# A change to a kernel

A Trainium2 kernel in raw Bass. Each change is traced through the code before it is run; then its result is given, and at the end why.

## The inputs

From the reference program:

~~~python
D_MODEL = 1024
BATCH = 1
SEQ = 256
DEPTH = 1
SSD_EXPAND = 2
D_INNER = SSD_EXPAND * D_MODEL
SSD_HEAD_DIM = 64
SSD_HEADS = D_INNER // SSD_HEAD_DIM
SSD_GROUPS = 8
SSD_STATE = 128
SSD_CONV = 5
SSD_CHUNK = 128
CONV_DIM = D_INNER + 2 * SSD_GROUPS * SSD_STATE
ATTN_HEAD_DIM = 64
ATTN_Q_HEADS = D_MODEL // ATTN_HEAD_DIM
ATTN_KV_HEADS = 4
ATTN_WIDTH = ATTN_Q_HEADS * ATTN_HEAD_DIM
KV_WIDTH = ATTN_KV_HEADS * ATTN_HEAD_DIM
WINDOW = 128
BLOCK = 128
N_BUCKETS = 32
MAX_DISTANCE = 128
D_FF = 4 * D_MODEL
EPS = 1e-6
IN_SPLITS = (D_INNER, CONV_DIM, 2 * SSD_HEADS, ATTN_WIDTH, KV_WIDTH, KV_WIDTH, 2 * D_MODEL)
N_IN = sum(IN_SPLITS)
GRID_W = 64
N_HEADS = 8
HEAD_DIM = 64
ATTN_WIDTH_2 = N_HEADS * HEAD_DIM
CONV_WIDTH = D_MODEL // 2
CONV_K = 3
WIN_ROWS_MAX = 8
WIN_COLS = 16
Q_COL_BLOCK = 16
KEY_COL_SPAN = 32
D_FF_2 = 4 * D_MODEL
NEG_INF = -1e30
PROJ_SPLITS = [ATTN_WIDTH_2, ATTN_WIDTH_2, ATTN_WIDTH_2, CONV_WIDTH, CONV_WIDTH, CONV_WIDTH, D_MODEL]
def setup_inputs(seed=0):
    out = dict(first_inputs(seed))
    for name, value in second_inputs(seed + 1).items():
        if name != "x":
            out[name + "_2"] = value
    return out
def setup_inputs(seed=0):
    import zlib
    import numpy as np
    out = dict(_drawn_inputs(seed))
    spreads = {}
    factors = {'attn_sink': 8.0,
     'norm1_g_2': 4.884,
     'q_norm_g_2': 64.0,
     'k_norm_g_2': 64.0,
     'norm2_g_2': 35.408,
     'rpb_2': 8.0}
    for name, (base, spread) in spreads.items():
        noise = np.random.default_rng([zlib.crc32(name.encode()), seed]).standard_normal(out[name].shape)
        drawn = base * np.exp(spread * noise) if base else spread * noise
        out[name] = __import__('jax').numpy.asarray(drawn.astype(out[name].dtype))
    for name, factor in factors.items():
        out[name] = (out[name] * factor).astype(out[name].dtype)
    return out
~~~

## The kernel

This version passes the check below. Parts that the changes do not touch are left out, as marked.

~~~python
import math
from contextlib import ExitStack
import concourse.bass as bass
from concourse import mybir
F32 = mybir.dt.float32
F32R = mybir.dt.float32r
I32 = mybir.dt.int32
ALU = mybir.AluOpType
ACT = mybir.ActivationFunctionType
AX_X = mybir.AxisListType.X
P = 128
TOK = 256
RT = TOK // P
D = 1024
EPS = 1e-6
NEG = -1e30
D_INNER = 2048
HEADS = 32
GROUPS = 8
PER_GROUP = HEADS // GROUPS
GW = D_INNER // GROUPS
# ... lines 22 to 33 left out
RPB_ROWS, RPB_COLS = 15, 31
GRID_W = 64
# ... lines 36 to 38 left out
AHEAD = 2
# ... lines 40 to 48 left out
S_GATE = 31
S_AO = 39
S_SO = 43
S_WO = 51
S_MI = 55
S_MO = 71
S_Q2 = 87
# ... lines 56 to 66 left out
SLOTS = 147
# ... lines 68 to 72 left out
PARAM_AT = {}
# ... lines 74 to 92 left out
    for name, first, form, count in STRETCHES:
        assert first == len(table)
        before = sum(row[0] == name for row in table)
# ... lines 96 to 104 left out
def build(nc, w_stream, w_dt, x_in, params_in, table_in, onehot_in, gate_bias_in, post_in, rpb_in,
# ... lines 106 to 108 left out
    with ctx:
        base = (nc.sbuf_base + 31) // 32 * 32
        def at(name, shape, offset, dt=F32):
            return nc.alloc_sbuf_tensor_at(name, shape, dt, offset=base + offset)
# ... lines 113 to 120 left out
        def param(name):
            first, width = PARAM_AT[name]
# ... lines 123 to 125 left out
        tri = param("tri").rearrange("p (m k) -> p m k", m=4)
# ... lines 127 to 162 left out
        bc = at("bc", [P, 16, TOK], 116736)
# ... lines 164 to 169 left out
        zg_half = [at(f"zg{i}", [P, RT, D], home) for i, home in enumerate((167776, 175968))]
        def xtok(rows, first, count):
            return xtok_half[first // D][:, rows, first % D:first % D + count]
        def zg(rows, first, count):
            return zg_half[first // D][:, rows, first % D:first % D + count]
        all_rows = slice(0, RT)
# ... lines 176 to 184 left out
        prob_t1 = [at(f"prob_t1_{i}", [P, RT, 4, P], 124928 + 4096 * i) for i in range(2)]
        onehot = at("onehot", [33, REL_W], 133120)
        table = at("table", [33, Q_HEADS], 135168)
        rel_row = at("rel_row", [Q_HEADS, REL_W], 137216)
# ... lines 189 to 195 stand in the diff
        adt_wide = at("adt_wide", [P, 4, 4, HEADS], 175968)
        ndt_wide = at("ndt_wide", [P, 4, 4, HEADS], 184160)
        cum_hi = at("cum_hi", [P, 4, P], 178016, F32R)
        cum_lo = at("cum_lo", [P, 4, P], 180064)
        cum_sign = at("cum_sign", [P, 4, P], 182112)
        cum = at("cum", [P, 4, P], 198496)
        cum_l = [at("cum_l0", [P, 2, PER_GROUP, P], 194400, F32R), at("cum_l1", [P, 2, PER_GROUP, P], 202592, F32R)]
        cum_s = [at("cum_s0", [P, 4, P], 206688, F32R), at("cum_s1", [P, 4, P], 155712, F32R)]
        state = at("state", [P, 2, GW], 208736)
        x_state = at("x_state", [P, 2, GW], 210784)
# ... lines 206 to 230 left out
        ps = ctx.enter_context(nc.psum_tensor("ps", [P, 8, 512], F32))
        def sem(name):
            return ctx.enter_context(nc.semaphore(name))
        landed = [sem(f"piece_landed{i}") for i in range(RAW_RING)]
        hi_ready, lo_ready, piece_done = sem("hi_ready"), sem("lo_ready"), sem("piece_done")
        half_landed, half_lo = sem("half_landed"), sem("half_lo")
        quarter_hi = [sem(f"quarter_hi{i}") for i in range(2)]
        warm_ready = sem("warm_ready")
        filled = [sem(f"bank_filled{b}") for b in range(8)]
        drained = [sem(f"bank_drained{b}") for b in range(8)]
        act_chain, dve_chain = sem("act_chain"), sem("dve_chain")
        x_landed = [sem(f"x_landed{r}") for r in range(RT)]
        first_params_landed, params_landed, rel_landed = (
            sem("first_params_landed"), sem("params_landed"), sem("rel_landed"))
        row_one, rel_saved, bias1_landed = sem("row_one"), sem("rel_saved"), sem("bias1_landed")
        pads_zero, a_ready = sem("pads_zero"), sem("a_ready")
        ssq_ready, meansq_ready, root_ready = sem("ssq_ready"), sem("meansq_ready"), sem("root_ready")
        hn_ready, turned_hi, x_ready = sem("hn_ready"), sem("turned_hi"), sem("x_ready")
        tile_hi = sem("tile_hi")
        dt_neg, dt_exp, adt_ready, state_scaled = sem("dt_neg"), sem("dt_exp"), sem("adt_ready"), sem("state_scaled")
        negmax_ready, exp_ready, prob_ready, ot_hi_ready = (
# ... lines 252 to 257 stand in the diff
        adt_wide_ready, cum_hi_ready, tables_ready, cum_s_ready = (
            sem("adt_wide_ready"), sem("cum_hi_ready"), sem("tables_ready"), sem("cum_s_ready"))
        gated, gsq_ready, gmean_ready, groot_ready, y_normed = (
            sem("gated"), sem("gsq_ready"), sem("gmean_ready"), sem("groot_ready"), sem("y_normed"))
        gate_bias_landed, gate_bias_second, gate_bias_rest, gate_ready = (
            sem("gate_bias_landed"), sem("gate_bias_second"), sem("gate_bias_rest"), sem("gate_ready"))
        mixed_ready, post_landed = sem("mixed_ready"), sem("post_landed")
        lows_out, square_ready, ff_hi_ready, ff_ready = (
            sem("lows_out"), sem("square_ready"), sem("ff_hi_ready"), sem("ff_ready"))
        bias2_landed, bias2_masked = sem("bias2_landed"), sem("bias2_masked")
        hsum_ready, hmean_ready, hroot_ready, qk_normed = (
            sem("hsum_ready"), sem("hmean_ready"), sem("hroot_ready"), sem("qk_normed"))
        tap2_ready, conv2_ready, co_hi_ready, co_ready = (
            sem("tap2_ready"), sem("conv2_ready"), sem("co_hi_ready"), sem("co_ready"))
        scale_ready, wide_ready = sem("scale_ready"), sem("wide_ready")
        out_saved = sem("out_saved")
        uses, fills, where = [0] * 8, [0] * 8, {}
        def ready(eng, key):
            eng.wait_ge(*where[key][2])
        def emptied(eng, key):
            eng.wait_ge(drained[where[key][0]], where[key][1] + 1)
        def drain_of(key):
            return drained[where[key][0]], 1
# ... lines 281 to 284 left out
        def _(pe):
# ... lines 286 to 309 left out
            def stream_hi_first(s):
                name, form, chunk, part, opens, closes = slots[s]
                hi, lo = w_hi[s % SPLIT_RING], w_lo[s % SPLIT_RING]
                turned_first, key = hi_first[name]
                if form == "wide":
# ... lines 315 to 334 left out
                    for i in range(4):
# ... lines 336 to 339 left out
                        if closes and i < 3:
                            ins.then_inc(*fill_of((name, chunk, i)))
# ... lines 342 to 397 left out
            def stream_q2(s):
                bank0 = 2 * pair[0]
                first_turned = 20
                for r in range(RT):
                    claim(("q2", 0, r), bank0 + r)
                    tokens = slice(r * P, r * P + P)
# ... lines 404 to 464 left out
            def stream_wide(s):
                name, form, chunk, part, opens, closes = slots[s]
# ... lines 467 to 494 left out
            def stream(s, between=None):
                name, form, chunk, part, opens, closes = slots[s]
# ... lines 497 to 681 left out
            def conv_turn(c):
                pe.wait_ge(conv_silu, c + 1)
# ... lines 684 to 698 left out
            def ssd_diagonal(g):
                claim(("y", g), 4)
                pe.wait_ge(decay_scaled, 2 * (g + 1))
                for c in range(RT):
                    for h in range(PER_GROUP):
                        o = c * GW + h * HD
                        f = g * GW + h * HD
                        ins = pe.matmul(ps[:, 4, o:o + HD], decay[g % 2][c][:, h, :], xtok(c, f, HD),
                                        start=True, stop=True)
                ins.then_inc(*fill_of(("y", g)))
            def ssd_states(g):
                claim(("state", g), 7)
                pe.wait_ge(x_state_ready, 2 * (g + 1))
                for i in range(RT):
                    ins = pe.matmul(ps[:, 7, i * GW:i * GW + GW], btok[:, 1 - i, g * P:g * P + P],
                                    x_state[:, i, :], start=True, stop=True)
                ins.then_inc(*fill_of(("state", g)))
            def ssd_decay(g, c):
                pe.wait_ge(cum_s_ready, g + 1)
                for d in range(2):
                    key = ("decay", g, c, d)
                    claim(key, 5 + d)
                    pe.matmul(ps[:, 5 + d, :], cum_s[g % 2][:, 2 * c + d, :], cum_l[c][:, d, :, :],
# ... lines 722 to 732 stand in the diff
                claim("cum", 6)
                pe.wait_ge(adt_wide_ready, 1)
                for u in range(4):
                    pe.matmul(ps[:, 6, u * P:u * P + P], adt_wide[:, u].rearrange("p q h -> p (q h)"),
                              tri[:, u % 2], start=True, stop=False)
# ... lines 738 to 740 left out
            def ssd_cb(g):
                claim(("cb", g), 7)
                for c in range(RT):
                    ins = pe.matmul(ps[:, 7, c * P:c * P + P], bc[:, g, c * P:c * P + P],
                                    bc[:, 8 + g, c * P:c * P + P], start=True, stop=True)
                ins.then_inc(*fill_of(("cb", g)))
            def ssd_across(g):
                emptied(pe, ("state", g))
                claim(("off", g), 7)
                for i in range(RT):
                    ins = pe.matmul(ps[:, 7, i * GW:i * GW + GW], bc[:, 8 + g, i * P:i * P + P],
                                    state[:, i, :], start=True, stop=True)
                ins.then_inc(*fill_of(("off", g)))
            def slot_middle(s):
                if 0 <= s - 10 < 8:
                    values1(s - 10)
                if 0 <= s - 97 < 4:
                    values2(s - 97)
                if s in TURN_AT:
# ... lines 760 to 766 stand in the diff
                    ssd_diagonal(s - 29)
                    ssd_across(s - 29)
            turn_between = {"mo": lambda: norm2_turn(0), "wo2": lambda: norm_turn(3, row_and_half)}
            pe.wait_ge(warm_ready, 1)
# ... lines 771 to 774 left out
            for s in range(SLOTS):
                name, form, chunk, part, opens, closes = slots[s]
# ... lines 777 to 828 left out
                if 0 <= s - 27 < GROUPS:
                    if s == 27:
                        pe.wait_ge(conv_silu, 8)
# ... lines 832 to 898 left out
        def _(act):
            chain = [0]
            def link(ins):
                chain[0] += 1
                ins.then_inc(act_chain, 1)
                act.wait_ge(act_chain, chain[0])
            def split_hi(s):
# ... lines 906 to 910 left out
                act.activation(split_home(s)[0][:, 0:width(s)], raw[s % RAW_RING][:, 0:width(s)],
                               ACT.Copy).then_inc(hi_ready, 1)
# ... lines 913 to 934 left out
            def mix_hi(j):
                for q in range(4):
                    ready(act, (f"mix{j}", q))
                    act.activation(ht_hi[:, 2 * q:2 * q + 2, :],
                                   ps[:, bank((f"mix{j}", q)), :].rearrange("p (a b) -> p a b", a=2),
                                   ACT.Copy).then_inc(turned_hi, 1)
# ... lines 941 to 955 left out
            def norm2_hi(r):
                for k in range(2):
                    ready(act, ("norm2", r, k))
                    for i in range(4):
                        f = 4 * k + i
                        ins = act.activation(ht_hi[:, f, r * P:r * P + P],
                                             ps[:, bank(("norm2", r, k)), i * P:i * P + P],
                                             ACT.Copy, scale=gain[:, 2, f:f + 1])
                    ins.then_inc(turned_hi, 1)
            def exps(a, logit, first, sink):
                act.wait_ge(negmax_ready, first + a + 1)
                k = a % 2
                for h in range(4):
                    ins = act.activation(logit[k][:, h, :], logit[k][:, h, :], ACT.Exp,
                                         bias=soft[:, k, 1, h:h + 1], accum_out=soft[:, k, 3, h:h + 1])
                if sink:
                    ins = act.activation(soft[:, k, 4, :], soft[:, k, 2, :], ACT.Exp)
                ins.then_inc(exp_ready, 1)
# ... lines 974 to 981 stand in the diff
                               ACT.Exp).then_inc(*drain_of(key))
            def values_hi(a):
                r, tile = a // 4, 2 * (a % 4)
                ready(act, ("a1o", a))
                act.activation(ot_hi[:, tile:tile + 2, r * P:r * P + P],
                               ps[:, 7, 0:2 * P].rearrange("p (h i) -> p h i", h=2),
                               ACT.Copy).then_inc(ot_hi_ready, 1)
            def conv_active(c):
# ... lines 990 to 992 left out
                dest = acc_of(c)[:, :, :] if c < 4 else bc[:, 4 * (c - 4):4 * (c - 4) + 4, :]
                act.activation(dest, acc_of(c)[:, :, :], ACT.Silu).then_inc(conv_silu, 1)
            def prob_out(name, a, half, prob_t):
                key = (name + "p", a, half)
                ready(act, key)
                act.activation(prob_t[a % 2][:, :, 2 * half:2 * half + 2, :],
                               ps[:, 6 + half, :].rearrange("p (j h i) -> p j h i", j=2, h=2),
                               ACT.Copy).then_inc(*drain_of(key))
            def feed_forward(name, c):
                first = 8 * (name == "mi2") + c
                for half in range(2):
                    b = 4 * (c % 2) + 2 * half
                    ready(act, (name, c, 2 * half)), ready(act, (name, c, 2 * half + 1))
                    if c or name == "mi2":
                        act.wait_ge(ff_ready, 2 * first - 1 + half)
                    act.activation(ff_sum[half][:, :, :], ps[:, b:b + 2, TOK:2 * TOK],
                                   ACT.Copy).then_inc(lows_out, 1)
                for half in range(2):
                    act.wait_ge(square_ready, 2 * first + half + 1)
                    act.activation(ff_hi[:, 4 * c + 2 * half:4 * c + 2 * half + 2, :], ff_sum[half][:, :, :],
                                   ACT.Copy).then_inc(ff_hi_ready, 1)
# ... lines 1014 to 1025 left out
            for j in range(4):
                turned_hi_gain("norm0", j, ht_hi, lambda f: gain[:, 0, f:f + 1])
                if j == 0:
                    act.wait_ge(half_landed, 16)
                    act.activation(w_hi[0][:, 512:1024], raw[0][:, 512:1024], ACT.Copy).then_inc(quarter_hi[1], 1)
                    act.wait_ge(landed[0], 16)
                    act.activation(w_hi[0][:, 1024:], raw[0][:, 1024:], ACT.Copy).then_inc(hi_ready, 1)
            split_hi(1)
            for s in range(SLOTS):
                if 0 <= s - 28 < GROUPS:
                    g = s - 28
                    key = ("cb", g)
                    ready(act, key)
                    if g:
# ... lines 1040 to 1052 stand in the diff
                    act.activation(rel_row[:, :], ps[0:Q_HEADS, 4, :], ACT.Copy).then_inc(*drain_of("rel"))
                if s == 1:
                    act.wait_ge(params_landed, 16)
                    act.activation(a_pos[:, :], param("a_log"), ACT.Exp).then_inc(a_ready, 1)
                if name == "q" and closes:
                    for half in range(2):
                        ready(act, ("q", chunk, half))
                        f = 4 * chunk + 2 * half
                        act.activation(q_t[:, f:f + 2, ::-1],
                                       ps[:, bank(("q", chunk, half)), :].rearrange("p (a b) -> p a b", a=2),
                                       ACT.Copy, scale=HD ** -0.5).then_inc(*drain_of(("q", chunk, half)))
                if name == "kv" and closes:
                    for half, dest in enumerate((k_t, v_tok)):
                        ready(act, ("kv", 0, half))
                        act.activation(dest[:, :, :],
                                       ps[:, bank(("kv", 0, half)), :].rearrange("p (a b) -> p a b", a=2),
                                       ACT.Copy).then_inc(*drain_of(("kv", 0, half)))
                if s == S_DT + 1:
                    act.wait_ge(dt_neg, 1)
                    act.activation(dtw[:, 2], dtw[:, 1], ACT.Exp).then_inc(dt_exp, 1)
                if 0 <= s - 10 < 8:
                    values_hi(s - 10)
                if s in TURN_AT:
# ... lines 1076 to 1081 left out
                    act.activation(dest, ps[:, 4, :], ACT.Copy).then_inc(*drain_of(("turn", c, 0)))
                for c in SILU_AT.get(s, ()):
                    conv_active(c)
                if s == 9:
                    ready(act, "sums")
                    act.activation(sums[:, :, :], ps[:, 7, 0:4 * HEADS].rearrange("p (a b) -> p a b", a=4),
                                   ACT.Exp).then_inc(*drain_of("sums"))
                if 0 <= s - 8 < 8:
                    exps(s - 8, logit1, 0, True)
                if name == "xbc" and closes:
# ... lines 1092 to 1099 left out
                    for half in range(2):
                        key = ("xbc", c, half)
                        ready(act, key)
                        act.activation(conv_in[k][:, 2 * half:2 * half + 2, PAD:PAD + TOK],
                                       ps[:, bank(key), :].rearrange("p (a b) -> p a b", a=2),
                                       ACT.Copy).then_inc(*drain_of(key))
# ... lines 1106 to 1114 left out
                if s == 16:
                    conv_active(0), conv_active(1)
                    emptied(act, ("z", 0, 0)), emptied(act, ("z", 0, 1))
                    act.activation(zg(all_rows, 0, 512), zg(all_rows, 0, 512), ACT.Silu).then_inc(z_first_silu, 1)
                if s == 18:
# ... lines 1120 to 1125 stand in the diff
                    for c in range(RT):
                        if g or c:
# ... lines 1128 to 1146 stand in the diff
                    act.wait_ge(gmean_ready, 1)
                    act.activation(gstat[:, 2, :], gstat[:, 1, :], ACT.Sqrt).then_inc(groot_ready, 1)
                if s == S_GATE + 7:
                    for c in range(4):
# ... lines 1151 to 1158 left out
                if s == S_MI - 1:
                    act.preload_act_table(ACT.Sqrt)
# ... lines 1161 to 1180 left out
                if name in ("q2", "k2") and closes:
# ... lines 1182 to 1184 left out
                    for r in range(RT):
# ... lines 1186 to 1192 left out
                        act.activation(ff_tmp[0][:, :], ps[:, bank(key), :],
                                       ACT.Square, scale=scale).then_inc(*drain_of(key))
# ... lines 1195 to 1197 left out
                if name == "v2" and closes:
                    for r in range(RT):
                        ready(act, ("v2", 0, r))
                        act.activation(v2[:, r, :], ps[:, bank(("v2", 0, r)), :],
                                       ACT.Copy, scale=row_scale[:, 0, r:r + 1]).then_inc(*drain_of(("v2", 0, r)))
                if s == 93:
                    for j in range(4):
                        key = ("qk", j)
                        ready(act, key)
                        act.activation(qk2_t[:, 2 * j:2 * j + 2, ::-1 if j < 2 else 1],
                                       ps[:, bank(key), :].rearrange("p (a b) -> p a b", a=2),
                                       ACT.Copy, scale=qk_gain[:, j // 2:j // 2 + 1]).then_inc(*drain_of(key))
                if 0 <= s - 95 < 4:
                    exps(s - 95, logit2, 8, False)
                if 0 <= s - 97 < 4:
# ... lines 1213 to 1215 left out
                    act.activation(o2_hi[:, 2 * g:2 * g + 2, r * P:r * P + P],
                                   ps[:, 7, 0:2 * P].rearrange("p (h i) -> p h i", h=2),
                                   ACT.Copy).then_inc(ot_hi_ready, 1)
# ... lines 1219 to 1226 left out
                if s == S_CH2 + 4:
                    act.wait_ge(conv2_ready, 1)
                    act.activation(co_hi[:, :, :], acc2[:, :, :], ACT.Copy).then_inc(co_hi_ready, 1)
                if name == "g2" and closes:
                    for r in range(RT):
# ... lines 1232 to 1236 left out
                        act.activation(gates2[:, r, chunk * 512:chunk * 512 + 512], ps[:, bank(key), :],
                                       ACT.Sigmoid, scale=row_scale[:, 0, r:r + 1]).then_inc(*drain_of(key))
# ... lines 1239 to 1249 left out
        def _(dve):
            chain = [0]
            def link(ins):
                chain[0] += 1
                ins.then_inc(dve_chain, 1)
                dve.wait_ge(dve_chain, chain[0])
            def split_lo(s):
                dve.wait_ge(hi_ready, s + 1)
                hi, lo = split_home(s)
                dve.tensor_tensor(lo[:, 0:width(s)], raw[s % RAW_RING][:, 0:width(s)], hi[:, 0:width(s)].bitcast(F32),
                                  ALU.subtract).then_inc(lo_ready, 1)
# ... lines 1261 to 1365 left out
            def softmax_sink(a):
                k, r, u = a % 2, a // 4, a % 4
                sink, at0 = param("sink"), P * (1 - r)
# ... lines 1369 to 1386 left out
            def softmax_max(name, a, logit, bias):
# ... lines 1388 to 1390 left out
                for half in range(2):
                    key = (name + "s", a, half)
                    ready(dve, key)
                    dve.scalar_tensor_tensor(logit[k][:, 2 * half:2 * half + 2, :],
                                             ps[:, 4 + half, :].rearrange("p (h j) -> p h j", h=2),
                                             HD ** -0.5, bias(half), ALU.mult,
                                             ALU.add).then_inc(*drain_of(key))
# ... lines 1398 to 1400 left out
            def values_lo(a):
                r, tiles = a // 4, slice(2 * (a % 4), 2 * (a % 4) + 2)
                dve.wait_ge(ot_hi_ready, a + 1)
                dve.tensor_tensor(ot_lo[:, tiles, r * P:r * P + P],
                                  ps[:, 7, 0:2 * P].rearrange("p (h i) -> p h i", h=2),
                                  ot_hi[:, tiles, r * P:r * P + P].bitcast(F32),
                                  ALU.subtract).then_inc(*drain_of(("a1o", a)))
            def softmax_divide(a, logit, first, sink):
                k = a % 2
                dve.wait_ge(exp_ready, first + a + 1)
# ... lines 1411 to 1435 left out
            def minus_log_dt():
# ... lines 1437 to 1451 left out
                dve.scalar_tensor_tensor(ndt[:, :, :], p, -2.0, f, ALU.mult, ALU.add).then_inc(ndt_ready, 1)
# ... lines 1453 to 1471 left out
            def per_head(values, count):
                return values.unsqueeze(2).to_broadcast([P, count, HD])
            def ssd_choose(g, c):
                ready(dve, ("decay", g, c, 0)), ready(dve, ("decay", g, c, 1))
                both = [ps[:, 5 + d, :].rearrange("p (h l) -> p h l", h=PER_GROUP) for d in range(2)]
                dve.copy_predicated(both[0], tri[:, 2].bitcast(I32).unsqueeze(1).to_broadcast([P, PER_GROUP, P]),
                                    both[1]).then_inc(*drain_of(("decay", g, c, 1)))
            def ssd_weigh(g, c):
                emptied(dve, ("decay", g, c, 0))
                if c == 0:
                    emptied(dve, ("cb", g))
                w = decay[g % 2][c]
# ... lines 1484 to 1489 stand in the diff
                for c in range(RT):
                    ins = dve.tensor_tensor(v[:, c], dt[:, c, HEADS:2 * HEADS].rearrange("p (g h) -> p g h", g=GROUPS),
                                            ps[:, 4, c * GROUPS:c * GROUPS + GROUPS].unsqueeze(2)
                                            .to_broadcast([P, GROUPS, PER_GROUP]), ALU.mult)
                ins.then_inc(*drain_of("twins"))
# ... lines 1495 to 1510 stand in the diff
                                            ps[:, 7, i * GW:i * GW + GW].rearrange("p (h d) -> p h d", h=PER_GROUP),
                                            per_head(sums[:, i, 4 * g:4 * g + 4], 4), ALU.mult)
                ins.then_inc(*drain_of(("off", g)))
                dve.tensor_tensor(own, ps[:, 4, :].rearrange("p (c f) -> p c f", c=2), own, ALU.add).then_inc(*drain_of(("y", g)))
                emptied(dve, ("off", g))
                emptied(dve, ("y", g))
# ... lines 1517 to 1524 stand in the diff
                    key = ("gate", chunk, r)
                    ready(dve, key)
                    v = gates[:, r, chunk * 512:chunk * 512 + 512]
                    dve.tensor_tensor(v, ps[:, bank(key), :], v, ALU.add).then_inc(*drain_of(key))
            def decay_tables():
                dve.wait_ge(cum_hi_ready, 1)
                dve.tensor_tensor(cum_lo[:, :, :], ps[:, 6, :].rearrange("p (u l) -> p u l", u=4),
                                  cum_hi[:, :, :].bitcast(F32), ALU.subtract).then_inc(*drain_of("cum"))
                link(dve.tensor_scalar(cum_sign[:, :, :], cum_hi[:, :, :].bitcast(F32), quad[:, 0:1], None, ALU.mult))
                emptied(dve, "cum")
                link(dve.scalar_tensor_tensor(cum[:, :, :], cum_lo[:, :, :], quad[:, 1:2], cum_sign[:, :, :],
                                              ALU.mult, ALU.add))
                for c in range(RT):
                    for j in range(PER_GROUP):
# ... lines 1539 to 1541 left out
            def feed_forward(name, c):
                first = 8 * (name == "mi2") + c
                for half in range(2):
                    v = ff_sum[half]
                    dve.wait_ge(lows_out, 2 * first + half + 1)
                    for i in range(2):
                        key = (name, c, 2 * half + i)
                        dve.tensor_tensor(v[:, i, :], ps[:, bank(key), 0:TOK], v[:, i, :],
                                          ALU.add).then_inc(*drain_of(key))
# ... lines 1551 to 1553 left out
                for half in range(2):
                    dve.wait_ge(ff_hi_ready, 2 * first + half + 1)
# ... lines 1556 to 1558 left out
            def mix(j, dest, first, second):
                for r in range(RT):
                    for n in range(2):
# ... lines 1562 to 1565 left out
                        own, other = (a, b) if j == 0 else (b, a)
                        dve.tensor_tensor(own, ps[:, 2 * n + r, :], own, ALU.mult).then_inc(*drain_of(key))
                        emptied(dve, key)
                        emptied(dve, (first, n, r))
                        dve.tensor_tensor(a, a, b, ALU.add).then_inc(mixed_ready, 1)
            def gate_first(name, dest, half):
                for r in range(RT):
                    for n in range(2):
                        ready(dve, (name, n, r))
                        v = dest[:, r, half * D + n * 512:half * D + n * 512 + 512]
                        dve.tensor_tensor(v, ps[:, 2 * n + r, :], v, ALU.mult).then_inc(*drain_of((name, n, r)))
# ... lines 1577 to 1579 left out
            for kt in range(2):
                cols = slice(512 * kt, 512 * kt + 512)
# ... lines 1582 to 1585 left out
            for j in range(4):
                turned_lo_gain("norm0", j, ht_hi, ht_lo, lambda f: gain[:, 0, f:f + 1])
                if j == 0:
                    dve.wait_ge(hi_ready, 1)
                    dve.tensor_tensor(w_lo[0][:, 1024:], raw[0][:, 1024:], w_hi[0][:, 1024:].bitcast(F32),
# ... lines 1591 to 1598 stand in the diff
                    c = TURN_AT[s]
                    ready(dve, ("turn", c, 1))
                    dest = xtok(1, c * 512, 512) if c < 4 else \
                        btok[:, 1, (c - 4) * 512:(c - 4) * 512 + 512]
                    dve.tensor_copy(dest, ps[:, 5, :]).then_inc(*drain_of(("turn", c, 1)))
                late = s in (S_WO - 1, S_MI - 1, S_WO2 - 1, S_MI2 - 1)
                if s == S_SO - 1:
                    dve.wait_ge(gate_ready, 1)
# ... lines 1607 to 1613 stand in the diff
                name, form, chunk, part, opens, closes = slots[s]
                if s == 0:
                    dve.wait_ge(params_landed, 16)
                if s == S_DT:
                    ready(dve, "dt")
                    dve.tensor_copy(dt_feat[0:64, :], ps[0:64, bank("dt"), 0:TOK]).then_inc(*drain_of("dt"))
                if s == S_DT + 1:
                    ready(dve, "dt_turn")
                    for r in range(RT):
                        ins = dve.tensor_tensor(dtw[:, 0, r], ps[:, 6, r * 64:r * 64 + 64],
                                                param("dt_bias"), ALU.add)
                    ins.then_inc(*drain_of("dt_turn"))
# ... lines 1626 to 1648 left out
                if s == 16:
                    dve.tensor_copy(adt_wide[:, :, :, :], adt[:, :, :].rearrange("p c (d h) -> p (c d) h", d=2)
                                    .unsqueeze(2).to_broadcast([P, 4, 4, HEADS]))
                    dve.memset(ndt_wide[:, :, 0:2, :], 0.0)
                    dve.tensor_copy(ndt_wide[:, :, 2:4, :], ndt[:, :, :].rearrange("p c (d h) -> p (c d) h", d=2)
# ... lines 1654 to 1674 stand in the diff
                    if chunk == 2:
                        dve.wait_ge(gate_bias_rest, 32)
                    gate_bias(chunk)
                if s == 37:
                    dve.wait_ge(gsq_ready, 16)
                    mean(GW, gstat[:, 1, :], gstat[:, 0, :]).then_inc(gmean_ready, 1)
                    dve.wait_ge(groot_ready, 1)
                    link(dve.reciprocal(gstat[:, 1, :], gstat[:, 2, :]))
                    for g in range(GROUPS):
                        for c in range(RT):
                            v = xtok(c, g * GW, GW)
# ... lines 1686 to 1715 left out
                if s == S_Q2 + 2:
                    ready(dve, "scale")
                    dve.tensor_copy(scale_row[:, 0, :], ps[:, 4, 0:TOK]).then_inc(*drain_of("scale"))
                    emptied(dve, "scale")
                    link(dve.tensor_tensor(scale_row[:, 1, :], scale_row[:, 0, :], scale_row[:, 0, :], ALU.mult))
                if name in ("cb2", "cc2") and closes:
                    dest, power = (cb2, 0) if name == "cb2" else (cc2, 1)
                    for half in range(2):
                        key = (name, 0, half)
                        ready(dve, key)
                        dve.tensor_tensor(dest[:, 2 * half:2 * half + 2, :],
                                          ps[:, bank(key), :].rearrange("p (a b) -> p a b", a=2),
                                          scale_row[:, power, :].unsqueeze(1).to_broadcast([P, 2, TOK]),
                                          ALU.mult).then_inc(*drain_of(key))
                if name in ("q2", "k2") and closes:
                    part_of = 0 if name == "q2" else 1
                    for r in range(RT):
                        emptied(dve, (name, 0, r))
                        o = (2 * part_of + r) * HEADS2
                        dve.tensor_reduce(hstat[:, 0, o:o + HEADS2],
                                          ff_tmp[0][:, :].rearrange("p (h d) -> p h d", h=HEADS2), AX_X,
                                          ALU.add).then_inc(hsum_ready, 1)
# ... lines 1738 to 1748 left out
                if 0 <= s - 97 < 4:
# ... lines 1750 to 1752 left out
                    dve.tensor_tensor(o2_lo[:, 2 * g:2 * g + 2, r * P:r * P + P],
                                      ps[:, 7, 0:2 * P].rearrange("p (h i) -> p h i", h=2),
                                      o2_hi[:, 2 * g:2 * g + 2, r * P:r * P + P].bitcast(F32),
                                      ALU.subtract).then_inc(*drain_of(("a2o", a)))
# ... lines 1757 to 1809 left out
        def _(pool):
            chain = [0]
            def link(ins):
                chain[0] += 1
                ins.then_inc(pool_chain, 1)
                pool.wait_ge(pool_chain, chain[0])
# ... lines 1816 to 1869 left out
            for row in range(4):
                for row2 in range(4):
                    at0 = (row2 - row + 7) * RPB_COLS + 15 - (GRID_W - 1)
# ... lines 1873 to 1889 left out
def packed(inputs):
# ... lines 1891 to 1921 left out
    at = np.arange(P)
    k, l = at[:, None], at[None, :]
    col = GRID_W - 1 - at % GRID_W
    first = np.clip(col - 8, 0, GRID_W - 16)[:, None]
# ... lines 1926 to 1971 left out
~~~

## The check

Each version is built for the chip and then run in the instruction-level simulator with its race detector on. The run must end, and the outputs must be finite and agree with the reference within bounds. A version can fail by a data race, a semaphore race, a deadlock, NaN or inf, wrong values, a read of memory that it has not written, or a refusal by the build. The simulator fills memory that was never written with NaN and refuses most reads of bytes that still belong to an earlier tile.

## Change 1, to the kernel above

~~~diff
--- before.py
+++ after.py
@@ -189,7 +189,7 @@
         gates = at("gates", [P, RT, 2 * D], 192352)
         decay = [[at(f"decay{i}_{c}", [P, PER_GROUP, P], 142400 + 4096 * i + 2048 * c) for c in range(RT)]
                  for i in range(2)]
-        twins = at("twins", [P, GROUPS, TOK], 146496)
+        twins = [at(f"twins{i}", [P, GROUPS // 2, P], home) for i, home in enumerate((150592, 152640, 178016, 182112))]
         cb = at("cb", [P, RT, P], 154688)
         ndt = at("ndt", [P, RT, 2 * HEADS], 158272)
         own_skip = at("own_skip", [P, RT, HEADS], 158784)
@@ -252,6 +252,7 @@
             sem("negmax_ready"), sem("exp_ready"), sem("prob_ready"), sem("ot_hi_ready"))
         conv_tap0, conv_tapped, conv_silu, z_first_silu = (
             sem("conv_tap0"), sem("conv_tapped"), sem("conv_silu"), sem("z_first_silu"))
+        z_last_silu = sem("z_last_silu")
         ndt_ready = sem("ndt_ready")
         decay_scaled, twins_ready, x_state_ready = sem("decay_scaled"), sem("twins_ready"), sem("x_state_ready")
         pool_chain = sem("pool_chain")
@@ -722,11 +723,11 @@
                               start=True, stop=True).then_inc(*fill_of(key))
             def twin_sums():
                 claim("twins", 4)
-                pe.wait_ge(twins_ready, 1)
+                pe.wait_ge(twins_ready, 4)
                 for c in range(RT):
                     for g in range(GROUPS):
                         at0 = c * GROUPS + g
-                        ins = pe.matmul(ps[:, 4, at0:at0 + 1], twins[:, g, c * P:c * P + P], tri[:, 0, P - 1:P],
+                        ins = pe.matmul(ps[:, 4, at0:at0 + 1], twins[2 * c + g // 4][:, g % 4, :], tri[:, 0, P - 1:P],
                                         start=True, stop=True)
                 ins.then_inc(*fill_of("twins"))
             def cumulate():
@@ -760,7 +761,7 @@
                     conv_turn(TURN_AT[s])
                 if 0 <= s - 28 < GROUPS:
                     ssd_decay(s - 28, 1)
-                    if s == 28:
+                    if s == 29:
                         twin_sums()
                 if 0 <= s - 29 < GROUPS:
                     ssd_states(s - 29)
@@ -974,8 +975,6 @@
             def decay_exps(g, c):
                 key = ("decay", g, c, 0)
                 emptied(act, ("decay", g, c, 1))
-                if g == 1 and c == 0:
-                    ready(act, "twins")
                 if g >= 2:
                     ready(act, ("y", g - 2))
                 act.activation(decay[g % 2][c][:, :, :], ps[:, 5, :].rearrange("p (h l) -> p h l", h=PER_GROUP),
@@ -1040,13 +1039,12 @@
                         act.wait_ge(decay_scaled, 2 * g)
                     act.activation(cb[:, :, :], ps[:, 7, 0:2 * P].rearrange("p (c l) -> p c l", c=2),
                                    ACT.Copy).then_inc(*drain_of(key))
+                    decay_exps(g, 0)
                 late = s in (S_MI - 1, S_MI2 - 1)
                 if s + AHEAD < SLOTS and s != S_Q2 - 1 and not late:
                     split_hi(s + AHEAD)
                 if s == S_Q2 - 2:
                     split_hi(S_Q2 + 1)
-                if 0 <= s - 28 < GROUPS:
-                    decay_exps(s - 28, 0)
                 name, form, chunk, part, opens, closes = slots[s]
                 if s == 0:
                     ready(act, "rel")
@@ -1120,6 +1118,18 @@
                     ready(act, "cum")
                     act.activation(cum_hi[:, :, :], ps[:, 6, :].rearrange("p (u l) -> p u l", u=4),
                                    ACT.Copy).then_inc(cum_hi_ready, 1)
+                if 0 <= s - 29 < GROUPS:
+                    key = ("state", s - 29)
+                    ready(act, key)
+                    act.activation(state[:, :, :], ps[:, 7, :].rearrange("p (a b) -> p a b", a=2),
+                                   ACT.Copy).then_inc(*drain_of(key))
+                if 0 <= s - 28 < GROUPS:
+                    decay_exps(s - 28, 1)
+                if s == 31:
+                    for c in (2, 3):
+                        emptied(act, ("z", c, 0)), emptied(act, ("z", c, 1))
+                    act.activation(zg_half[1][:, :, :], zg_half[1][:, :, :], ACT.Silu).then_inc(z_last_silu, 1)
+                    act.preload_act_table(ACT.Exp)
                 if 0 <= s - 30 < GROUPS:
                     g = s - 30
                     act.wait_ge(gated, g + 1)
@@ -1128,19 +1138,16 @@
                             act.wait_ge(gsq_ready, 2 * g + c)
                         act.activation(junk[:, :], xtok(c, g * GW, GW), ACT.Square,
                                        accum_out=gstat[:, 0, 2 * g + c:2 * g + c + 1]).then_inc(gsq_ready, 1)
-                if 0 <= s - 29 < GROUPS:
-                    key = ("state", s - 29)
-                    ready(act, key)
-                    act.activation(state[:, :, :], ps[:, 7, :].rearrange("p (a b) -> p a b", a=2),
-                                   ACT.Copy).then_inc(*drain_of(key))
-                if 0 <= s - 28 < GROUPS:
-                    decay_exps(s - 28, 1)
+                if s == 27:
+                    act.preload_act_table(ACT.Exp)
                 if name == "z" and closes:
+                    if chunk == 3:
+                        ready(act, "twins")
                     for r in range(RT):
                         key = ("z", chunk, r)
                         ready(act, key)
                         act.activation(zg(r, chunk * 512, 512), ps[:, bank(key), :],
-                                       ACT.Silu if chunk else ACT.Copy).then_inc(*drain_of(key))
+                                       ACT.Silu if chunk == 1 else ACT.Copy).then_inc(*drain_of(key))
                 if s == 26:
                     conv_active(7)
                 if s == 37:
@@ -1484,6 +1491,37 @@
                 dve.tensor_tensor(w[:, :, :], w[:, :, :],
                                   cb[:, c, :].unsqueeze(1).to_broadcast([P, PER_GROUP, P]),
                                   ALU.mult).then_inc(decay_scaled, 1)
+            def make_twins():
+                dve.wait_ge(conv_silu, 8)
+                for c in range(RT):
+                    for half in range(2):
+                        first, tokens = 4 * half, slice(c * P, c * P + P)
+                        dve.tensor_tensor(twins[2 * c + half][:, :, :], bc[:, first:first + 4, tokens],
+                                          bc[:, GROUPS + first:GROUPS + first + 4, tokens],
+                                          ALU.mult).then_inc(twins_ready, 1)
+            def scan_slot(s):
+                g, last = s - 28, s - 29
+                if g < GROUPS:
+                    ssd_choose(g, 0)
+                    ssd_weigh(g, 0)
+                if last > 0:
+                    ssd_skip(last)
+                if g < GROUPS:
+                    ssd_choose(g, 1)
+                if last == 0:
+                    own_terms()
+                    ssd_skip(0)
+                if g == 0:
+                    make_twins()
+                else:
+                    split_lo(s + 1)
+                if g < GROUPS:
+                    ssd_weigh(g, 1)
+                if s == S_GATE + 5:
+                    dve.wait_ge(gate_bias_second, 32)
+                    gate_bias(1)
+                if last >= 0:
+                    ssd_gate(last)
             def own_terms():
                 ready(dve, "twins")
                 v = own_skip[:, :, :].rearrange("p c (g h) -> p c g h", g=GROUPS)
@@ -1495,16 +1533,15 @@
                 emptied(dve, "twins")
                 link(dve.tensor_tensor(own_skip[:, :, :], own_skip[:, :, :],
                                        param("d_skip").unsqueeze(1).to_broadcast([P, RT, HEADS]), ALU.add))
-            def ssd_gate(g):
-                own = xtok(all_rows, g * GW, GW)
-                ready(dve, ("y", g))
+            def ssd_skip(g):
                 dve.wait_ge(x_state_ready, 2 * (g + 1))
                 for c in range(RT):
                     v = xtok(c, g * GW, GW).rearrange("p (h d) -> p h d", h=PER_GROUP)
                     ins = dve.tensor_tensor(v, v, per_head(own_skip[:, c, 4 * g:4 * g + 4], 4), ALU.mult)
                 link(ins)
-                if g + 1 < GROUPS:
-                    ssd_weigh(g + 1, 1)
+            def ssd_gate(g):
+                own = xtok(all_rows, g * GW, GW)
+                ready(dve, ("y", g))
                 ready(dve, ("off", g))
                 for i in range(RT):
                     ins = dve.tensor_tensor(y_off[:, i].rearrange("p (h d) -> p h d", h=PER_GROUP),
@@ -1517,8 +1554,10 @@
                 link(dve.tensor_tensor(own, own, y_off[:, :, :], ALU.add))
                 if g == 0:
                     dve.wait_ge(z_first_silu, 1)
-                elif g % 2 == 0:
-                    emptied(dve, ("z", g // 2, 0)), emptied(dve, ("z", g // 2, 1))
+                elif g == 2:
+                    emptied(dve, ("z", 1, 0)), emptied(dve, ("z", 1, 1))
+                elif g == 4:
+                    dve.wait_ge(z_last_silu, 1)
                 dve.tensor_tensor(own, own, zg(all_rows, g * GW, GW), ALU.mult).then_inc(gated, 1)
             def gate_bias(chunk):
                 for r in range(RT):
@@ -1591,8 +1630,8 @@
                                       ALU.subtract).then_inc(lo_ready, 1)
             split_lo(1)
             for s in range(SLOTS):
-                if 0 <= s - 28 < GROUPS:
-                    ssd_choose(s - 28, 0)
+                if 28 <= s <= 36:
+                    scan_slot(s)
                 if 0 <= s - 10 < 8:
                     values_lo(s - 10)
                 if s in TURN_AT:
@@ -1607,7 +1646,9 @@
                     gate_first("ao", gates, 1)
                 if s == LAST_TAPS:
                     conv_taps(7, (2, 3))
-                if s + AHEAD < SLOTS and s != S_Q2 - 1 and not late:
+                if 37 <= s <= 39:
+                    split_lo(s + 1)
+                if s + AHEAD < SLOTS and s != S_Q2 - 1 and not late and not 28 <= s < 39:
                     split_lo(s + AHEAD)
                 if s == S_Q2 - 2:
                     split_lo(S_Q2 + 1)
@@ -1654,21 +1695,6 @@
                                     .unsqueeze(2).to_broadcast([P, 4, 2, HEADS])).then_inc(adt_wide_ready, 1)
                 if s == 18:
                     decay_tables()
-                if s == 27:
-                    dve.wait_ge(conv_silu, 8)
-                    dve.tensor_tensor(twins[:, :, :], bc[:, 0:GROUPS, :], bc[:, GROUPS:2 * GROUPS, :],
-                                      ALU.mult).then_inc(twins_ready, 1)
-                if 0 <= s - 28 < GROUPS:
-                    ssd_weigh(s - 28, 0)
-                    ssd_choose(s - 28, 1)
-                if s == 28:
-                    ssd_weigh(0, 1)
-                    own_terms()
-                if s == S_GATE + 5:
-                    dve.wait_ge(gate_bias_second, 32)
-                    gate_bias(1)
-                if 0 <= s - 29 < GROUPS:
-                    ssd_gate(s - 29)
                 if name == "gate" and closes and chunk != 1:
                     if chunk == 0:
                         dve.wait_ge(gate_bias_landed, 32)
~~~

### Trace

1. The diff, in order.
 - `twins` changes from one 8192-byte tensor at 146496 to four `[P, 4, P]` tensors at 150592, 152640, 178016 and 182112.
 - New semaphore `z_last_silu`.
 - `twin_sums` waits for `twins_ready` 4, indexes the four pieces, and moves from slot 28 to slot 29 (bank 4).
 - `decay_exps` loses the wait on `"twins"`; `decay_exps(g, 0)` moves ahead of `split_hi`.
 - The state copy and `decay_exps(g, 1)` move ahead of the squares. z chunks 2 and 3 are copied, then take Silu in place at slot 31. Chunk 3 waits for `"twins"`. Exp preloads are added.
 - DVE: `make_twins`, `scan_slot`, and `ssd_gate` split into `ssd_skip` and `ssd_gate`. `split_lo` runs one piece ahead in slots 28 to 39.
 - The gate waits for z change; the slot-27 and scan lines of the late part of the loop are removed.

2. Do the four homes collide? Each piece is 4·128·4 = 2048 bytes. `decay` ends at 142400 + 8192 = 150592, so pieces 0 and 1 fill 150592 to 154688, where `cb` begins. Those bytes belonged to the old `twins`. With `decay[1]` no longer beneath `twins`, the wait removed from `decay_exps` has lost its purpose. Pieces 2 and 3 lie on `cum_hi` and `cum_sign`. The printed readers of those are in `decay_tables` at slot 18, on DVE itself. Its lines 1539-1541 are left out.

3. Does z overwrite pieces 2 and 3 while PE reads them? `zg_half[1]` starts at 175968 with 4096 bytes per row. Chunk 3 is bytes 2048 to 4096 of each row: 178016 to 180064 and 182112 to 184160, exactly these two pieces. Chunk 2 takes the other halves. The added `if chunk == 3: ready(act, "twins")` waits for the last twin matmul, and the skill's TensorE page states that matmuls complete in program order. This closes.

4. Is the Silu of z complete before its use? Groups 0 and 1 use chunk 0 and `z_first_silu`. Groups 2 and 3 use chunk 1, still Silu on the way out. Groups 4 to 7 use `zg_half[1]`; `elif g == 4` waits for `z_last_silu` 1, and later groups follow on the same engine. The in-place Silu waits for all four z drains. This closes.

5. Is a piece of `split_lo` lost or doubled? Slot 27 makes 29. Slot 28 makes none because `g == 0` makes twins. Slots 29 to 36 make 30 to 37; 37, 38 and 39 make 38, 39 and 40; slot 39 also makes 41 by the ordinary line, since `28 <= s < 39` excludes it no longer. The sequence is unbroken, and each piece precedes its PE slot.

6. Is there a cycle in slots 28 and 29? Slot 28 on DVE: choose(0,0), weigh(0,0), choose(0,1), four twins, weigh(0,1), leaving `twins_ready` 4 and `decay_scaled` 2. Slot 29 on DVE: choose(1,0), weigh(1,0), choose(1,1), `own_terms`, `ssd_skip(0)`, `split_lo(30)`, weigh(1,1), `ssd_gate(0)`. On PE, `ssd_decay(1, 1)`, then `twin_sums`, then `ssd_states(0)`, then `ssd_diagonal(0)`, then `ssd_across(0)`. `own_terms` needs only `twin_sums`, whose waits were met in slot 28. `ssd_gate(0)` needs y and off, which need the ACT state copy. No printed wait runs backwards.

7. Which waits went with the split of `ssd_gate`? The old function began with `ready(dve, ("y", g))`, then waited for `x_state_ready`, then wrote
 `ins = dve.tensor_tensor(v, v, per_head(own_skip...), ALU.mult)` with `v = xtok(c, g * GW, GW)`.
 The new `ssd_skip` keeps only `dve.wait_ge(x_state_ready, 2 * (g + 1))`; the `("y", g)` wait now opens the new `ssd_gate`, after the write. Who else reads these bytes? `ssd_diagonal(g)` passes `xtok(c, f, HD)` with `f = g * GW + h * HD` as its moving operand: exactly the group's 256 columns, for both c. The old wait on y was the order between that read and the in-place multiply.

8. Does another wait order the two for g = 0? `ssd_diagonal(0)` has `claim(("y", 0), 4)` and `decay_scaled` 2. The claim needs bank 4 drained of `"twins"`, which `own_terms` signals from its multiply, before its last add and before `ssd_skip(0)`. `decay_scaled` 2 came in slot 28. So PE may start the diagonal once the drain arrives, while DVE goes on to `ssd_skip(0)`. DVE's wait `x_state_ready` 2 concerns x_state; PE passed that same value in `ssd_states(0)`, ahead of the diagonal, so it says nothing of the diagonal having finished. `choose(1,1)` waited on a matmul that precedes the diagonal, and `"twins"` likewise. Neither direction is ordered.

9. A middle and the last trip. In slot 30, `ssd_skip(1)` runs between weigh(2,0) and choose(2,1). `ssd_diagonal(1)` waits for `decay_scaled` 4, reached by weigh(1,1) in slot 29, and for bank 4 drained by `ssd_gate(0)`, also slot 29. Both precede `ssd_skip(1)`. DVE's waits before it are met by decays issued ahead of that diagonal and by `x_state_ready` 4. In slot 36, `ssd_skip(7)` comes first, with nothing but `x_state_ready` 16, while `ssd_diagonal(7)` needs `decay_scaled` 16 from slot 35. Every group has the same gap.

10. Could the diagonal be meant to read multiplied values? The gate adds bank 4 to `own`, so `own` is the skip term and the diagonal is the separate product of decay with the plain x. Values would also suffer wherever the multiply lands first, but the unordered access precedes any comparison of outputs. The skill's architecture page says engines run in parallel and synchronize only through semaphores; nothing on PE's or DVE's queue supplies the missing order.

11. Forecast. The twin homes, z Silu, split count and slot order hold on the printed lines. The write of `xtok` in `ssd_skip` against the read in `ssd_diagonal` is unordered in all eight groups, starting with group 0 in slot 29. A race detector should report that before wrong values can be compared.

Verdict before the run: it fails with a data race (chance of passing: 4 in 100).

### Result

The version failed with a data race.

~~~text
RaceCondition: Single-core race (core 0)
WRITE(xtok0_87) without proper synchronization with prior op READ(xtok0_87) which is PE instruction #1486, but this WRITE is only synchronized with PE instructions through #1483.
Prior Instruction I-1865 :  PE Matmult wait:S[decay_scaled]>=2 out=[dt.float32@ps_set+2048:[[4096, 128], [1, 64]]] in=[dt.float32@xtok0_87_set:[[2048, 128], [1, 64]], dt.float32@decay0_0_107_set:[[512, 128], [1, 128]]] start_tensor_calc=True stop_tensor_calc=True tile_size=(128, 128) tile_position=(0, 0) 
Current Instruction I-8382 : DVE TensorTensor wait:S[x_state_ready]>=2 out=[dt.float32@xtok0_87_set:[[2048, 128], [1, 256]]] in=[dt.float32@xtok0_87_set:[[2048, 128], [1, 256]], dt.float32@own_skip_117_set:[[64, 128], [1, 4], [0, 64]]] op=AluOpType.mult 
Prior Instruction Traceback:
  File
~~~

## Trying a fix

Steps 7 to 9 found it: DVE I-8382 multiplies xtok0_87 after x_state_ready>=2, synchronized through PE #1483, while PE #1486 (I-1865, bank 4) reads it. `ssd_skip` must wait for `("y", g)` before its multiply; one line there covers all eight groups and keeps the new order.

~~~diff
--- before.py
+++ after.py
@@ -1535,4 +1535,5 @@
                                        param("d_skip").unsqueeze(1).to_broadcast([P, RT, HEADS]), ALU.add))
             def ssd_skip(g):
+                ready(dve, ("y", g))
                 dve.wait_ge(x_state_ready, 2 * (g + 1))
                 for c in range(RT):
~~~

The fill of `("y", g)` rides on the last diagonal matmul, so every xtok read precedes the multiply. The risk is a cycle, since the wait now stands before `choose(g + 1, 1)`. The diagonal needs `decay_scaled` from the previous slot and bank 4 drained by `own_terms` or the previous gate, all earlier on DVE; the decay before it needs only `choose(g + 1, 0)`. Left-out Pool waits and a second hidden race remain possible. Chance of passing: 85 in 100.

The patched version passed the check.

The run confirms the added wait in the simulator; the patched version was not run on a chip. It cures the fault, giving up the overlap of skip multiply and diagonal. "needs only `choose(g + 1, 0)`" is false: bank 5 also needs `decay_exps(g + 1, 0)`. The wait stands before `choose(g + 1, 1)` for groups 1 to 6 only. By the printed lines, calling `ssd_skip` after `ready(dve, ("y", g))` in `ssd_gate` would also mend it; that was not run.

## Why change 1 failed

The deciding rule is in the code and the message: a write over bytes that another engine reads first needs a wait, direct or through another engine, that is met only once that read has finished. Before the change, `ready(dve, ("y", g))` stood ahead of the multiply, so the diagonal had finished. The Trainium skill's architecture page says engines run in parallel and synchronize only through semaphores, so a chip could feed the diagonal multiplied x (not run).

The trace in hindsight. The forecast was right. Steps 7 and 8 decided it. Step 1 has a small false count, "`split_lo` runs one piece ahead in slots 28 to 39": slot 28 makes no piece, as step 5 itself says, so the one-ahead slots are 29 to 39. Step 9's middle trip, and with it "Every group has the same gap", rests on the unprinted placement of `ssd_decay(g, 0)` and `ssd_cb`; the message shows group 0 only. Step 2 could not read the last lines of `decay_tables`, 1539 to 1541, which are not printed. Step 6 is wrong that y and off both "need the ACT state copy": only off does, since `emptied(pe, ("state", g))` stands in `ssd_across`, which PE runs after the diagonal. The patched version keeps the twin homes, z Silu and `split_lo` order, so its pass bears out the conclusions of steps 2 to 6 for the simulator.

To carry over. When a function is split so that an in-place write moves earlier, list each wait that stood before that write, and check that every other engine's earlier read of those bytes is still waited for, directly or through another wait.
